# A change to a kernel

A Trainium2 kernel in Tile. Each change is traced through the code before it is run; then its result is given, and at the end why.

## The inputs

From the reference program:

~~~python
D_MODEL = 1024
BATCH = 1
SEQ = 1024
DEPTH = 1
MEM_LEN = 256
NORM_EPS = 1e-6
MASK_VALUE = -1e30
TINY = 1e-30
HG_HEADS = 4
HG_DK = 128
HG_DV = 128
HG_WIDTH = HG_HEADS * HG_DK
HG_VWIDTH = HG_HEADS * HG_DV
HG_CHUNK = 64
DA_HEADS = 4
DA_DK = 64
DA_DV = 2 * DA_DK
DA_WIDTH = DA_HEADS * 2 * DA_DK
DA_VWIDTH = DA_HEADS * DA_DV
Q_BLOCK = 128
ALIBI_MAX_BIAS = 8.0
RW_HEADS = 8
RW_HEAD = 64
RW_WIDTH = RW_HEADS * RW_HEAD
RW_DECAY_RANK = 64
RW_A_RANK = 64
RW_GATE_RANK = 128
RW_COLS = 3 * RW_WIDTH + RW_DECAY_RANK + RW_A_RANK + RW_GATE_RANK
RW_GN_EPS = 64e-5
RW_SPLITS = (RW_WIDTH, 2 * RW_WIDTH, 3 * RW_WIDTH, 3 * RW_WIDTH + RW_DECAY_RANK,
             3 * RW_WIDTH + RW_DECAY_RANK + RW_A_RANK)
N_BRANCH = 3
BRANCH_WIDTH = 512
OFF_HG_F = HG_WIDTH
OFF_HG_I = 2 * HG_WIDTH
OFF_HG_G = OFF_HG_I + HG_VWIDTH
OFF_DA_Q = OFF_HG_G + HG_VWIDTH
OFF_DA_K = OFF_DA_Q + DA_WIDTH
OFF_DA_V = OFF_DA_K + DA_WIDTH
OFF_RW = OFF_DA_V + DA_VWIDTH
XA_HEADS = 4
D_FF = 2816
~~~

The reference program's inputs, by name, type and shape:

~~~text
x: float32 [1, 1024, 1024]
mem: float32 [1, 256, 1024]
norm_mix_g: float32 [1, 1024]
w_in: float32 [1, 1024, 8448]
b_gate: float32 [1, 3072]
hgrn_lb_param: float32 [1, 512]
hgrn_norm_g: float32 [1, 512]
diff_lambda: float32 [1, 4, 64]
diff_subln_g: float32 [1, 128]
rwkv_mu: float32 [1, 1792]
rwkv_w0: float32 [1, 512]
rwkv_w_up: float32 [1, 64, 512]
rwkv_a0: float32 [1, 512]
rwkv_a_up: float32 [1, 64, 512]
rwkv_g_up: float32 [1, 128, 512]
rwkv_k_k: float32 [1, 512]
rwkv_k_a: float32 [1, 512]
rwkv_r_k: float32 [1, 8, 64]
rwkv_ln_g: float32 [1, 512]
rwkv_ln_b: float32 [1, 512]
w_branch: float32 [1, 3, 512, 1024]
w_out: float32 [1, 1024, 1024]
norm_xa_g: float32 [1, 1024]
norm_mem_g: float32 [1, 1024]
xa_wq: float32 [1, 1024, 1024]
xa_wkv: float32 [1, 1024, 2048]
xa_wo: float32 [1, 1024, 1024]
norm_ffn_g: float32 [1, 1024]
ffn_w_up: float32 [1, 1024, 5632]
ffn_conv_w: float32 [1, 3, 2816]
ffn_conv_b: float32 [1, 2816]
ffn_w_down: float32 [1, 2816, 1024]
final_norm_g: float32 [1024]
~~~

## The kernel

This version passes the check below. Parts that the changes do not touch are left out, as marked.

~~~python
import itertools
import math
from contextlib import ExitStack
import numpy as np
import concourse.bacc as _bacc
import concourse.bass as bass
import concourse.tile as tile
from concourse import mybir
from concourse.bass_utils import run_bass_kernel_spmd
F32 = mybir.dt.float32
F32R = mybir.dt.float32r
U8 = mybir.dt.uint8
BF16 = mybir.dt.bfloat16
AF = mybir.ActivationFunctionType
ALU = mybir.AluOpType
AX = mybir.AxisListType
PSUM = bass.MemoryType.PSUM
P = 128
S = 1024
DM = 1024
NK = 8
# ... lines 22 to 28 stand in the diff
    ("norm_mix_g", 8), ("norm_xa_g", 8), ("norm_mem_g", 8), ("norm_ffn_g", 8), ("b_gate", 24),
    ("hgrn_lb_param", 4), ("hgrn_norm_g", 4), ("diff_subln_g", 1), ("rwkv_mu", 14), ("rwkv_w0", 4),
    ("rwkv_a0", 4), ("rwkv_k_k", 4), ("rwkv_k_a", 4), ("rwkv_r_k", 4), ("rwkv_ln_g", 4), ("rwkv_ln_b", 4),
):
    PROWS[_name] = (_n, _cnt)
    _n += _cnt
NPROWS = _n
def shape_consts():
    f = np.float32
    c = {}
    c["c_ident"] = np.eye(128, dtype=f)
    i = np.arange(128)[:, None] % 64
    t = np.arange(64)[None, :]
    c["c_rwmask"] = np.concatenate([(i < t), (i <= t)], axis=1).astype(f)
    c["c_eye32"] = np.eye(32, dtype=f).reshape(1, 1024)
    head = (np.arange(128)[:, None] // 64 == np.arange(2)[None, :]).astype(f)
    c["c_ind"] = head
    c["c_blk"] = head @ head.T
# ... lines 47 to 59 left out
class K:
    def __init__(self, tc, I, ctx):
        self.tc, self.nc, self.I, self.ctx = tc, tc.nc, I, ctx
    def setup(self):
        nc, tc, I, ctx = self.nc, self.tc, self.I, self.ctx
# ... lines 65 to 72 left out
        with tc.tile_pool(name="rows", bufs=1) as rp:
# ... lines 74 to 90 left out
    def open_w(self, ctx, raw=2, hi=2, lo=2):
        self.wp = ctx.enter_context(self.tc.tile_pool(name="w", bufs=1))
        self.wb = (raw, hi, lo)
    def wsplit(self, src, nk, n, tag=""):
        nc, wp = self.nc, self.wp
        raw = wp.tile([P, nk, n], F32, tag="raw" + tag, name="raw", bufs=self.wb[0])
        nc.sync.dma_start(out=raw, in_=src.rearrange("(k p) n -> p k n", p=P))
        hi = wp.tile([P, nk, n], F32R, tag="whi" + tag, name="whi", bufs=self.wb[1])
        lo = wp.tile([P, nk, n], F32R, tag="wlo" + tag, name="wlo", bufs=self.wb[2])
        nc.scalar.copy(out=hi, in_=raw)
# ... lines 101 to 104 left out
    def job(self, src, evac, xhi, xlo, nk=NK):
        nc = self.nc
        hi, lo = self.wsplit(src, nk, P)
        ps = self.dps.tile([P, 1024], F32, tag="d", name="ps_d")
        for k in range(nk):
            for h in range(2):
                o = ps[:, 512 * h:512 * h + 512]
                nc.tensor.matmul(o, lhsT=hi[:, k, :], rhs=xhi(k, h), start=(k == 0), stop=False)
                yield
                nc.tensor.matmul(o, lhsT=hi[:, k, :], rhs=xlo(k, h), start=False, stop=False)
                yield
            for h in range(2):
# ... lines 117 to 120 left out
                yield
# ... lines 122 to 126 left out
    stream = iter(())
    fed = 0
    def feed(self, n, after):
        with self.tc.issue_after(after.ins):
            for _ in range(n):
                next(self.stream, None)
        self.fed += n
    def upto(self, n):
        while self.fed < n:
            next(self.stream, None)
            self.fed += 1
    def fill(self, n):
        for _ in range(n):
            next(self.stream, None)
        self.fed += n
    def drain(self):
        for _ in self.stream:
            pass
    def norm_tile(self, pool, xt, out, nm):
# ... lines 146 to 149 left out
        nc.gpsimd.tensor_scalar(out=ms, in0=ms, scalar1=1.0 / DM, scalar2=1e-6, op0=ALU.mult, op1=ALU.add)
# ... lines 151 to 163 left out
    def make_hT(self, pool):
# ... lines 165 to 168 left out
        with tc.tile_pool(name="xin", bufs=5) as xp:
            for h in range(2):
                xs = []
                for j in range(4):
                    i = 4 * h + j
                    xt = xp.tile([P, DM], F32, tag="xt", name="xt", bufs=4)
                    nc.sync.dma_start(out=xt, in_=self.I["x"][0, P * i:P * i + P, :])
                    xn = xp.tile([P, DM], F32, tag="xn", name="xn", bufs=6)
                    self.norm_tile(xp, xt, xn, "x")
                    xs.append(xn)
                self.transp_split(xs, "norm_mix_g", self.hT[0][h], self.hT[1][h], 4)
    def w_in(self, c0, n=P):
        return self.I["w_in"][0, :, c0:c0 + n]
    def rwkv(self, o_dram, gate_jobs):
        nc, tc, I = self.nc, self.tc, self.I
        V, A, G, T = nc.vector, nc.scalar, nc.gpsimd, nc.tensor
        with ExitStack() as ctx:
            sp = ctx.enter_context(tc.tile_pool(name="rws", bufs=1))
            bp = ctx.enter_context(tc.tile_pool(name="rwb", bufs=1))
            dp = ctx.enter_context(tc.tile_pool(name="rwd", bufs=2, space=bass.MemoryType.DRAM))
# ... lines 189 to 206 stand in the diff
            for o, n, a, b in ((omu, "rwkv_mu", -1.0, 1.0), (hw0, "rwkv_w0", 0.5, 0.0), (ha0, "rwkv_a0", 0.5, 0.0),
                               (nkk, "rwkv_k_k", -1.0, 0.0), (hkk, "rwkv_k_k", 0.5, 0.0),
                               (hka, "rwkv_k_a", 0.5, 0.0), (cka, "rwkv_k_a", -0.5, 1.0)):
                G.tensor_scalar(out=o, in0=self.pcs(n), scalar1=a, scalar2=b, op0=ALU.mult, op1=ALU.add)
            c2 = 0.5 * math.exp(-0.5)
            hv = (slice(0, 64), slice(64, 128))
            ch = lambda x: x.rearrange("p (c t) -> p c t", t=64)
            halves = (slice(0, 512), slice(512, 1024))
            def tl(tag, shape=None, bufs=1, dt=F32):
                return bp.tile(shape or [P, S], dt, tag=tag, name=tag, bufs=bufs)
            def zjob(c0, mi, out):
                def evac(ps):
                    t1 = tl("t1", [P, S + 1])
                    V.memset(t1[:, 0:1], 0.0)
                    A.activation(out=t1[:, 1:], in_=ps, func=AF.Identity, scale=self.pc("rwkv_mu", mi))
                    V.scalar_tensor_tensor(out=out(), in0=ps, scalar=omu[:, mi:mi + 1], in1=t1[:, 0:S], op0=ALU.mult, op1=ALU.add)
                yield from self.job(self.w_in(OFF_RW + c0), evac, self.hhi, self.hlo)
            def zshift(c0, mi, out):
                for _ in zjob(c0, mi, lambda: out):
                    pass
            def mm2(out, lhsT, rhs, start=True, stop=True):
                for e in range(2):
                    i = T.matmul(out[hv[e]], lhsT=lhsT[hv[e]], rhs=rhs[hv[e]], start=start, stop=stop, tile_position=(64 * e, 64 * e))
                return i
            def turn(src, evac, g0=0, g1=2, n=6):
                for g in range(g0, g1):
                    ps = self.mps.tile([P, 512], F32, tag="m", name="ps_turn")
                    for c in range(8):
                        i = mm2(ps[:, 64 * c:64 * c + 64], src[:, 8 * (g - g0) + c, :], idd)
                    self.feed(n, i)
                    evac(g, ps.rearrange("p (c t) -> p c t", t=64))
            wa_dram = dp.tile([2, 4, P, S], F32, name="wa_dram", bufs=1)
            g_dram = dp.tile([4, P, S], F32, name="g_dram", bufs=1)
            wu = tl("Vt", [P, 2, 512])
# ... lines 241 to 247 stand in the diff
                wuh, wul = wus[:, 0], wus[:, 1]
                A.copy(out=wuh, in_=wu)
                V.tensor_tensor(out=wul, in0=wu, in1=wuh.bitcast(F32), op=ALU.subtract)
                wdad = tl("Y")
                zshift(1536, 12, wdad)
                A.activation(out=wdad[0:64, :], in_=wdad[0:64, :], func=AF.Tanh)
                xs = tl("E", [P, 2, S], dt=F32R)
                for j, (a, b) in enumerate(((hv[0], hv[1]), (hv[1], hv[0]))):
                    A.copy(out=xs[a, j, :], in_=wdad[a, :])
                    V.tensor_tensor(out=xs[b, j, :], in0=wdad[a, :], in1=xs[a, j, :].bitcast(F32), op=ALU.subtract)
                yield
                for p in range(4):
                    for j, (a, bias) in enumerate(((hv[0], hw0), (hv[1], ha0))):
                        cs = slice(P * p, P * p + P)
                        for h, hs in enumerate(halves):
                            ps = self.mps.tile([P, 512], F32, tag="m", name="ps_up")
                            T.matmul(ps, lhsT=wuh[:, j, cs], rhs=xs[:, j, hs], start=True, stop=False)
                            i = T.matmul(ps, lhsT=wul[a, j, cs], rhs=xs[a, j, hs], start=False, stop=True)
# ... lines 266 to 269 left out
            def code_gates():
# ... lines 271 to 273 left out
                V.tensor_scalar(out=sgd, in0=sgd, scalar1=0.5, scalar2=0.5, op0=ALU.mult, op1=ALU.add)
                yield
                for p in range(4):
                    for h, hs in enumerate(halves):
                        ps = self.mps.tile([P, 512], F32, tag="m", name="ps_g")
                        i = T.matmul(ps, lhsT=gup[:, P * p:P * p + P], rhs=sgd[:, hs], start=True, stop=True)
                        self.feed(8, i)
                        g_ = tl(f"o{h + 1}", [P, 512])
                        A.copy(out=g_, in_=ps)
                        nc.sync.dma_start(out=g_dram[p, :, hs], in_=g_)
            Z = [{} for _ in range(4)]
            def zj(p, n):
                c0, mi = {"k": (512, 4), "r": (0, 0), "v": (1024, 8)}[n]
                def new():
                    Z[p][n] = tl(n)
                    return Z[p][n]
                yield from zjob(c0 + P * p, mi + p, new)
            def run(*jobs):
                for j in jobs:
                    for _ in j:
                        pass
            def pre_k(p):
                pp = slice(p, p + 1)
                W = Z[p]
                k_ = W["k"]
                thw, tha = tl("thw"), tl("tha")
# ... lines 300 to 306 stand in the diff
                gin = tl("gin")
                A.activation(out=gin, in_=thw, func=AF.Exp, scale=c2)
                gC = W["gC"] = tl("gC", [P, 16], bufs=2)
                V.tensor_copy(out=gC, in_=gam[:, :, 64])
                sq = tl("tmpa")
# ... lines 312 to 324 stand in the diff
                V.reciprocal(out=rinv, in_=rinv)
                A.activation(out=tha, in_=tha, func=AF.Identity, scale=hka[:, pp], bias=cka[:, pp])
                V.tensor_tensor(out=k_, in0=k_, in1=tha, op=ALU.mult)
                ma = mid_a(p, W)
                next(ma)
                V.tensor_tensor(out=Kt, in0=ch(k_), in1=ch(gin), op=ALU.mult)
                yield
                yield from ma
            def pre_rv(p):
                W = Z[p]
                k_, r_, v_, gam, AR = (W[n] for n in ("k", "r", "v", "gam", "AR"))
                V.tensor_tensor(out=AR[:, :, 1, :], in0=ch(r_), in1=gam[:, :, 1:65], op=ALU.mult)
                V.scalar_tensor_tensor(out=r_, in0=r_, scalar=self.pc("rwkv_r_k", p), in1=k_, op0=ALU.mult, op1=ALU.mult)
                bonus = W["bonus"] = dp.tile([P, S], F32, tag="bonus", name="bonus")
                bv = tl("t1")
                for hs in halves:
                    ps = self.mps.tile([P, 512], F32, tag="m", name="ps_b")
                    i = T.matmul(ps, lhsT=blk, rhs=r_[:, hs], start=True, stop=True)
# ... lines 343 to 345 left out
            def mid_a(p, W):
                AR, B, rinv = W["AR"], W["B"], W["rinv"]
                Ea = tl("Ea", [P, 16, 64])
                for g in range(2):
                    ps = self.mps.tile([P, 512], F32, tag="m", name="ps_pa")
                    for j in range(8):
                        i = mm2(ps[:, 64 * j:64 * j + 64], B[:, 8 * g + j, :], AR[:, 8 * g + j, 0, :])
                    self.feed(8, i)
                    for j in range(8):
                        c = 8 * g + j
                        V.scalar_tensor_tensor(out=Ea[:, c, :], in0=ps[:, 64 * j:64 * j + 64], scalar=rinv[:, c:c + 1],
                                               in1=mask[:, 0:64], op0=ALU.mult, op1=ALU.mult)
                scr = dp.tile([2, 2, 16, 32, 32], F32, tag="scr", name="scr")
                for e in range(2):
                    for b in range(2):
                        a = 64 * e + 32 * b
                        nc.sync.dma_start(out=scr[e, b].rearrange("c i t -> i c t"), in_=Ea[a:a + 32, :, 32 * b:32 * b + 32])
                D, Q, X = tl("thw", [64, 32, 32]), tl("tha", [64, 32, 32]), tl("tmpa", [64, 1024])
                nc.sync.dma_start(out=D, in_=scr.rearrange("e b c i t -> (e b c) i t"))
                nc.sync.dma_start(out=Q.rearrange("p i t -> p (i t)"), in_=I["c_eye32"].to_broadcast([64, 1024]))
                for i in range(31):
                    n, m = i + 1, 31 - i
                    x3 = X[:, 0:n * m].rearrange("p (a b) -> p a b", b=m)
                    V.tensor_tensor(out=x3, in0=Q[:, 0:n, i:i + 1].to_broadcast([64, n, m]),
                                    in1=D[:, i:i + 1, n:32].to_broadcast([64, n, m]), op=ALU.mult)
# ... lines 371 to 388 stand in the diff
                    A.copy(out=Td[a:a + 32], in_=ps3[a:a + 32])
                ps = self.mps.tile([P, 512], F32, tag="m", name="ps_m1")
                ps3 = ps.rearrange("p (c t) -> p c t", t=32)
                for c in range(16):
                    for a in (0, 64):
                        i = T.matmul(ps3[a + 32:a + 64, c, :], lhsT=Ea[a:a + 32, c, 32:64], rhs=Td[a:a + 32, c, :],
                                     start=True, stop=True, tile_position=(a, a + 32))
                self.feed(8, i)
                for a in (0, 64):
                    A.copy(out=M1[a + 32:a + 64], in_=ps3[a + 32:a + 64])
                ps = self.mps.tile([P, 512], F32, tag="m", name="ps_g1")
# ... lines 400 to 410 stand in the diff
                AR, B, Kt, rinv, v_ = W["AR"], W["B"], W["K"], W["rinv"], W["v"]
                Vt, Ktt = W["V"], W["Kt"] = tl("Vt", [P, 16, 64]), tl("Ktt", [P, 16, 64])
                E = W["E"] = tl("E", [P, 16, 320])
                turn(ch(v_), lambda g, ps: A.copy(out=Vt[:, 8 * g:8 * g + 8, :], in_=ps), n=0)
                yield
                turn(AR[:, :, 0, :], lambda g, ps: A.copy(out=E[:, 8 * g:8 * g + 8, 128:192], in_=ps))
                ARc = AR.rearrange("p c j t -> p c (j t)")
                for g in range(4):
                    ps = self.mps.tile([P, 512], F32, tag="m", name="ps_pk")
                    for j in range(4):
                        i = mm2(ps[:, P * j:P * j + P], Kt[:, 4 * g + j, :], ARc[:, 4 * g + j, :])
                    self.feed(6, i)
                    V.tensor_tensor(out=E[:, 4 * g:4 * g + 4, 192:320], in0=ps.rearrange("p (j t) -> p j t", t=128),
                                    in1=mask.unsqueeze(1).to_broadcast([P, 4, P]), op=ALU.mult)
                G.tensor_copy(out=AR[:, :, 0, :], in_=idd.unsqueeze(1).to_broadcast([P, 16, 64]))
                turn(B, lambda g, ps: V.tensor_tensor(out=E[:, 8 * g:8 * g + 8, 0:64], in0=ps,
                                                      in1=rinv[:, 8 * g:8 * g + 8].unsqueeze(2).to_broadcast([P, 8, 64]), op=ALU.mult))
                turn(Kt, lambda g, ps: A.copy(out=Ktt[:, 8 * g:8 * g + 8, :], in_=ps))
                for g in range(2):
                    ps = self.mps.tile([P, 512], F32, tag="m", name="ps_pr")
                    for j in range(8):
                        i = mm2(ps[:, 64 * j:64 * j + 64], B[:, 8 * g + j, :], AR[:, 8 * g + j, 1, :])
                    self.feed(6, i)
                    for j in range(8):
                        c = 8 * g + j
# ... lines 436 to 442 stand in the diff
                    for j in range(8):
                        i = mm2(ps[:, 64 * j:64 * j + 64], E[:, 8 * g + j, 192:256], Vt[:, 8 * g + j, :])
                    self.feed(6, i)
                    A.copy(out=E[:, 8 * g:8 * g + 8, 192:256], in_=ps.rearrange("p (c t) -> p c t", t=64))
                for g in range(4):
                    ps = self.mps.tile([P, 512], F32, tag="m", name="ps_TA")
                    for j in range(4):
                        i = mm2(ps[:, P * j:P * j + P], TT[:, 4 * g + j, :], E[:, 4 * g + j, 128:256])
                    self.feed(6, i)
                    A.copy(out=E[:, 4 * g:4 * g + 4, 128:256], in_=ps.rearrange("p (j t) -> p j t", t=128))
                for g in range(4):
                    ps = self.mps.tile([P, 512], F32, tag="m", name="ps_M")
                    for j in range(4):
                        i = mm2(ps[:, P * j:P * j + P], E[:, 4 * g + j, 128:192], E[:, 4 * g + j, 0:128])
                    self.feed(6, i)
                    V.tensor_tensor(out=ARc[:, 4 * g:4 * g + 4, :], in0=ps.rearrange("p (j t) -> p j t", t=128),
                                    in1=ARc[:, 4 * g:4 * g + 4, :], op=ALU.add)
            def chain(p, W):
                AR, E, Vt, Ktt, gC = (W[n] for n in ("AR", "E", "V", "Kt", "gC"))
                S_ = W["Y"] = tl("Y", [P, 16, 64])
                def outputs(g):
                    ps = self.mps.tile([P, 512], F32, tag="m", name="ps_Y")
                    for j in range(8):
                        c, o = 8 * g + j, ps[:, 64 * j:64 * j + 64]
                        mm2(o, E[:, c, 256:320], Vt[:, c, :], stop=False)
                        i = mm2(o, E[:, c, 64:128], E[:, c, 192:256], start=False, stop=(c == 0))
                        if c:
                            i = mm2(o, AR[:, c, 1, :], S_[:, c, :], start=False)
                    self.feed(6, i)
                    A.copy(out=S_[:, 8 * g:8 * g + 8, :], in_=ps.rearrange("p (c t) -> p c t", t=64))
                for c in range(15):
                    ps = cps.tile([P, 512], F32, tag="c", name="ps_c")[:, 0:64]
                    mm2(ps, Ktt[:, c, :], Vt[:, c, :], stop=False)
                    i = mm2(ps, E[:, c, 0:64], E[:, c, 192:256], start=False, stop=(c == 0))
                    if c:
                        i = mm2(ps, AR[:, c, 0, :], S_[:, c, :], start=False)
                    self.feed(2, i)
                    V.tensor_scalar(out=S_[:, c + 1, :], in0=ps, scalar1=gC[:, c:c + 1], scalar2=None, op0=ALU.mult)
                    if c == 8:
                        outputs(0)
                outputs(1)
            def out(p, W):
                for g in range(2):
                    Y = W["Y"][:, 8 * g:8 * g + 8, :]
                    hs = halves[g]
                    st, st2 = tl("gst", [P, 8]), tl("gst2", [P, 8])
                    V.tensor_reduce(out=st, in_=Y, op=ALU.add, axis=AX.X)
                    G.tensor_scalar(out=st, in0=st, scalar1=-1.0 / 64, scalar2=None, op0=ALU.mult)
                    V.tensor_tensor(out=Y, in0=Y, in1=st.unsqueeze(2).to_broadcast([P, 8, 64]), op=ALU.add)
                    yq = tl("o2", [P, 8, 64])
                    A.activation(out=yq, in_=Y, func=AF.Square)
                    V.tensor_reduce(out=st2, in_=yq, op=ALU.add, axis=AX.X)
                    G.tensor_scalar(out=st2, in0=st2, scalar1=1.0 / 64, scalar2=64e-5, op0=ALU.mult, op1=ALU.add)
# ... lines 496 to 498 left out
                    nc.sync.dma_start(out=bv, in_=W["bonus"][:, hs])
# ... lines 500 to 502 left out
                    G.tensor_tensor(out=o, in0=o, in1=bv, op=ALU.add)
                    g_ = tl("o1", [P, 512])
                    nc.sync.dma_start(out=g_, in_=g_dram[p, :, hs])
                    G.tensor_tensor(out=o, in0=o, in1=g_, op=ALU.mult)
                    nc.sync.dma_start(out=o_dram[p, :, hs], in_=o)
            ng = [0]
            def gates(n):
                js = range(ng[0], ng[0] + n)
                ng[0] += n
                return gate_jobs(js)
            cg, co = code_gates(), codes()
            next(co)
            run(zj(0, "k"))
            self.stream = itertools.chain(zj(0, "r"), zj(0, "v"))
            run(co)
            self.drain()
            self.stream = gates(GA)
            pk = pre_k(0)
            next(pk)
# ... lines 522 to 547 stand in the diff
                    run(pk)
            self.drain()
    def gate_jobs(self, pool, th_dram, js):
        nc = self.nc
        if not hasattr(self, "hb"):
            self.hb = self.cp.tile([P, 24], F32, name="hbgate")
            nc.gpsimd.tensor_scalar(out=self.hb, in0=self.pcs("b_gate"), scalar1=0.5, scalar2=None, op0=ALU.mult)
        for j in js:
            def evac(ps, j=j):
                th = pool.tile([P, S], F32, tag="th", name="th", bufs=1)
                nc.scalar.activation(out=th, in_=ps, func=AF.Tanh, scale=0.5, bias=self.hb[:, j:j + 1])
                nc.sync.dma_start(out=th_dram[j], in_=th)
            yield from self.job(self.w_in(OFF_GATE + P * j), evac, self.hhi, self.hlo)
    def gates(self, *a):
        for _ in self.gate_jobs(*a):
            pass
    def diff_setup(self, sp, tp):
        nc, I = self.nc, self.I
        V, A, G, T = nc.vector, nc.scalar, nc.gpsimd, nc.tensor
# ... lines 567 to 570 left out
        G.tensor_tensor(out=l2, in0=lam[:, 0::2, :], in1=lam[:, 1::2, :], op=ALU.mult)
        ls = tp.tile([P, 2], F32, name="ls")
        V.tensor_reduce(out=ls, in_=l2, op=ALU.add, axis=AX.X)
        A.activation(out=ls, in_=ls, func=AF.Exp)
        self.nlam = sp.tile([P, 1], F32, name="nlam")
        V.tensor_tensor(out=self.nlam, in0=ls[:, 1:2], in1=ls[:, 0:1], op=ALU.subtract)
        V.tensor_scalar(out=self.nlam, in0=self.nlam, scalar1=-0.2, scalar2=None, op0=ALU.add)
        self.subg = sp.tile([P, 1], F32, name="subg")
        G.tensor_scalar(out=self.subg, in0=self.pc("diff_subln_g"), scalar1=0.8, scalar2=None, op0=ALU.mult)
    def diff_head(self, bp, pps, h, o_dram):
        nc, I = self.nc, self.I
        V, A, G, T = nc.vector, nc.scalar, nc.gpsimd, nc.tensor
        def tl(tag, shape=None, bufs=1, dt=F32):
            return bp.tile(shape or [P, S], dt, tag=tag, name=tag, bufs=bufs)
# ... lines 585 to 587 left out
        A.activation(out=qT, in_=self.dense_m(self.w_in(OFF_DA + P * h), self.hhi, self.hlo), func=AF.Copy, scale=0.125)
        A.copy(out=kT, in_=self.dense_m(self.w_in(OFF_DA + 512 + P * h), self.hhi, self.hlo))
        A.copy(out=vT, in_=self.dense_m(self.w_in(OFF_DA + 1024 + P * h), self.hhi, self.hlo))
        Vt = tl("a_V", [P, 8, P], bufs=2)
        for g in range(2):
            ps = self.mps.tile([P, 512], F32, tag="m", name="ps_av")
            for j in range(4):
                T.transpose(ps[:, P * j:P * j + P], vT[:, P * (4 * g + j):P * (4 * g + j) + P], self.ident)
            A.copy(out=Vt[:, 4 * g:4 * g + 4, :], in_=ps.rearrange("p (j v) -> p j v", v=P))
        O = tl("a_O", [P, 8, P])
        for j in range(8):
# ... lines 599 to 601 left out
            for c in range(2):
                p_ = tl(f"a_p{c}", bufs=2 - c)
                for g, a in enumerate(range(0, n, 512)):
                    b = min(n, a + 512)
                    ps = pps.tile([P, 512], F32, tag="s", name="ps_s")
                    T.matmul(ps[:, 0:b - a], lhsT=qT[64 * c:64 * c + 64, P * j:P * j + P], rhs=kT[64 * c:64 * c + 64, a:b], start=True, stop=True)
                    V.tensor_tensor_reduce(out=p_[:, a:b], in0=ps[:, 0:b - a], in1=bias[:, 1024 - n + a:1024 - n + b], op0=ALU.add,
# ... lines 609 to 622 left out
            V.scalar_tensor_tensor(out=pr[0][:, 0:n], in0=pr[1][:, 0:n], scalar=cf, in1=pr[0][:, 0:n], op0=ALU.mult, op1=ALU.add)
            aT = tl("a_aT", [P, 8, P], 2)
            for g in range(0, j + 1, 4):
                m = min(4, j + 1 - g)
                ps = self.mps.tile([P, 512], F32, tag="m", name="ps_at")
                for i in range(m):
                    T.transpose(ps[:, P * i:P * i + P], pr[0][:, P * (g + i):P * (g + i) + P], self.ident)
                A.copy(out=aT[:, g:g + m, :], in_=ps[:, 0:P * m].rearrange("p (i q) -> p i q", q=P))
            ps = self.mps.tile([P, 512], F32, tag="m", name="ps_o")
            for i in range(j + 1):
                T.matmul(ps[:, 0:P], lhsT=aT[:, i, :], rhs=Vt[:, i, :], start=(i == 0), stop=(i == j))
            V.tensor_scalar(out=O[:, j, :], in0=ps[:, 0:P], scalar1=rz[:, 0:1], scalar2=None, op0=ALU.mult)
        sq = tl("a_vT")
        A.activation(out=sq, in_=O.rearrange("p j v -> p (j v)"), func=AF.Square)
        ss = tl("a_ss", [P, 8])
        V.tensor_reduce(out=ss, in_=sq.rearrange("p (j v) -> p j v", v=P), op=ALU.add, axis=AX.X)
        G.tensor_scalar(out=ss, in0=ss, scalar1=1.0 / P, scalar2=1e-6, op0=ALU.mult, op1=ALU.add)
        G.tensor_tensor(out=ss, in0=ss, in1=self.mhalf[:, 0:8], op=ALU.pow)
        G.tensor_tensor(out=O, in0=O, in1=ss.unsqueeze(2).to_broadcast([P, 8, P]), op=ALU.mult)
        o = tl("a_vT")
        for g in range(2):
            ps = self.mps.tile([P, 512], F32, tag="m", name="ps_ot")
            for j in range(4):
                T.transpose(ps[:, P * j:P * j + P], O[:, 4 * g + j, :], self.ident)
            A.activation(out=o[:, 512 * g:512 * g + 512], in_=ps, func=AF.Identity, scale=self.subg)
        nc.sync.dma_start(out=o_dram[h], in_=o)
    def hgrn_setup(self, sp, tp):
        nc, I = self.nc, self.I
        V, A, G, T = nc.vector, nc.scalar, nc.gpsimd, nc.tensor
        p_ = self.pcs("hgrn_lb_param")
        e = tp.tile([P, 4], F32, name="lb_e")
        G.tensor_tensor(out=e, in0=p_, in1=p_, op=ALU.subtract)
        A.activation(out=e, in_=e, func=AF.Exp)
        r = tp.tile([P, 4], F32, name="lb_r")
        V.reciprocal(out=r, in_=e)
        V.tensor_tensor(out=e, in0=e, in1=r, op=ALU.mult)
        self.lb = sp.tile([P, 4], F32, name="lb")
        V.tensor_tensor(out=self.lb, in0=e, in1=e, op=ALU.subtract)
        self.olb = sp.tile([P, 4], F32, name="olb")
        V.tensor_scalar(out=self.olb, in0=self.lb, scalar1=-1.0, scalar2=1.0, op0=ALU.mult, op1=ALU.add)
        self.hgn = sp.tile([P, 4], F32, name="hgn")
        G.tensor_scalar(out=self.hgn, in0=self.pcs("hgrn_norm_g"), scalar1=0.5, scalar2=None, op0=ALU.mult)
        self.reset128 = sp.tile([P, S], BF16, name="reset128")
        G.memset(self.reset128, 1.0)
        G.memset(self.reset128[:, 0::128], 0.0)
        self.lvl = sp.tile([P, 8, P], U8, name="lvl")
        lvf = tp.tile([P, 8, P], F32, name="lvf")
        nc.sync.dma_start(out=lvf, in_=I["c_lvl"])
        V.tensor_copy(out=self.lvl, in_=lvf)
    def hgrn_head(self, bp, pps, h, o_dram):
        nc, I = self.nc, self.I
        V, A, G, T = nc.vector, nc.scalar, nc.gpsimd, nc.tensor
        hh = slice(h, h + 1)
        def tl(tag, shape=None, bufs=1, dt=F32):
            return bp.tile(shape or [P, S], dt, tag=tag, name=tag, bufs=bufs)
        ps = self.dense_m(self.w_in(OFF_HG + 512 + P * h), self.hhi, self.hlo)
        x, e, L, b = tl("h_x"), tl("h_e"), tl("h_L"), tl("h_b")
        A.activation(out=x, in_=ps, func=AF.Copy, scale=-1.0)
        V.tensor_scalar(out=e, in0=x, scalar1=40.0, scalar2=None, op0=ALU.min)
        A.activation(out=e, in_=e, func=AF.Exp)
        A.activation(out=L, in_=e, func=AF.Ln, bias=1.0)
        A.activation(out=e, in_=e, func=AF.Ln, bias=1.0, scale=self.lb[:, hh])
        V.tensor_tensor(out=L, in0=L, in1=x, op=ALU.max)
        V.tensor_tensor(out=b, in0=e, in1=L, op=ALU.subtract)
        V.tensor_scalar(out=b, in0=b, scalar1=math.log(1e-30), scalar2=None, op0=ALU.max)
        V.tensor_tensor_scan(out=b, data0=self.reset128, data1=b, initial=0.0, op0=ALU.mult, op1=ALU.add)
        k_ = tl("h_k")
        V.tensor_tensor(out=k_, in0=x, in1=L, op=ALU.subtract)
        A.activation(out=k_, in_=k_, func=AF.Exp)
        V.tensor_scalar(out=k_, in0=k_, scalar1=self.olb[:, hh], scalar2=None, op0=ALU.mult)
        ps = self.dense_m(self.w_in(OFF_HG + P * h), self.hhi, self.hlo)
        q_ = tl("h_q")
        A.activation(out=q_, in_=ps, func=AF.Tanh, scale=0.5)
        V.scalar_tensor_tensor(out=q_, in0=q_, scalar=1.0, in1=ps, op0=ALU.add, op1=ALU.mult)
        vT = tl("h_x")
        A.copy(out=vT, in_=self.dense_m(self.w_in(OFF_HG + 1024 + P * h), self.hhi, self.hlo))
        Vt = tl("h_V", [P, 8, P])
        for g in range(2):
            ps = self.mps.tile([P, 512], F32, tag="m", name="ps_hv")
            for j in range(4):
                T.transpose(ps[:, P * j:P * j + P], vT[:, P * (4 * g + j):P * (4 * g + j) + P], self.ident)
            A.copy(out=Vt[:, 4 * g:4 * g + 4, :], in_=ps.rearrange("p (j v) -> p j v", v=P))
        b3 = b.rearrange("p (c t) -> p c t", t=P)
        qe, ke, el = tl("h_qe"), tl("h_ke"), tl("h_el", [P, 8])
        A.activation(out=qe, in_=b, func=AF.Exp)
        V.tensor_copy(out=el, in_=qe[:, 127::128])
        G.tensor_tensor(out=qe, in0=qe, in1=q_, op=ALU.mult)
        G.tensor_tensor(out=ke.rearrange("p (c t) -> p c t", t=P), in0=b3[:, :, 127:128].to_broadcast([P, 8, P]), in1=b3, op=ALU.subtract)
        A.activation(out=ke, in_=ke, func=AF.Exp)
        V.tensor_tensor(out=ke, in0=ke, in1=k_, op=ALU.mult)
        kt = tl("h_L", [P, 8, P])
        for g in range(2):
            ps = self.mps.tile([P, 512], F32, tag="m", name="ps_hk")
            for j in range(4):
                T.transpose(ps[:, P * j:P * j + P], ke[:, P * (4 * g + j):P * (4 * g + j) + P], self.ident)
            A.copy(out=kt[:, 4 * g:4 * g + 4, :], in_=ps.rearrange("p (j v) -> p j v", v=P))
        sc = tl("h_sc", [P, 8, P])
        G.memset(sc, 0.0)
        for li, hl in enumerate((64, 32, 16, 8, 4, 2, 1, 0)):
# ... lines 722 to 737 left out
            for g in range(2):
                ps = pps.tile([P, 512], F32, tag="s", name="ps_l")
                for j in range(4):
                    t0 = P * (4 * g + j)
                    T.matmul(ps[:, P * j:P * j + P], lhsT=ml[:, t0:t0 + P], rhs=mr[:, t0:t0 + P], start=True, stop=True)
# ... lines 743 to 746 left out
        for g in range(2):
            po = self.mps.tile([P, 512], F32, tag="m", name="ps_ho")
            for j in range(4):
                c = 4 * g + j
                q = po[:, P * j:P * j + P]
                T.matmul(q, lhsT=sc[:, c, :], rhs=Vt[:, c, :], start=True, stop=(c == 0))
                if c:
                    T.matmul(q, lhsT=qe[:, P * c:P * c + P], rhs=St, start=False, stop=True)
                if c < 7:
                    ps = self.mps.tile([P, 512], F32, tag="m", name="ps_hs")
                    T.matmul(ps[:, 0:P], lhsT=kt[:, c, :], rhs=Vt[:, c, :], start=True, stop=True)
# ... lines 758 to 760 left out
                    else:
                        V.scalar_tensor_tensor(out=Sn, in0=St, scalar=el[:, c:c + 1], in1=ps[:, 0:P], op0=ALU.mult, op1=ALU.add)
                    St = Sn
            A.activation(out=O[:, 4 * g:4 * g + 4, :], in_=po.rearrange("p (j t) -> p j t", t=P), func=AF.Copy, scale=0.5)
        sq = tl("h_e")
        A.activation(out=sq, in_=O.rearrange("p j v -> p (j v)"), func=AF.Square)
        ss = tl("h_ss", [P, 8])
        V.tensor_reduce(out=ss, in_=sq.rearrange("p (j v) -> p j v", v=P), op=ALU.add, axis=AX.X)
        G.tensor_scalar(out=ss, in0=ss, scalar1=1.0 / P, scalar2=1e-6, op0=ALU.mult, op1=ALU.add)
        G.tensor_tensor(out=ss, in0=ss, in1=self.mhalf[:, 0:8], op=ALU.pow)
        G.tensor_tensor(out=O, in0=O, in1=ss.unsqueeze(2).to_broadcast([P, 8, P]), op=ALU.mult)
        ps = self.dense_m(self.w_in(OFF_HG + 1536 + P * h), self.hhi, self.hlo)
        sg = tl("h_ke")
        A.activation(out=sg, in_=ps, func=AF.Tanh, scale=0.5)
        V.scalar_tensor_tensor(out=sg, in0=sg, scalar=1.0, in1=ps, op0=ALU.add, op1=ALU.mult)
        o = tl("h_L")
        for g in range(2):
            ps = self.mps.tile([P, 512], F32, tag="m", name="ps_ht")
            for j in range(4):
                T.transpose(ps[:, P * j:P * j + P], O[:, 4 * g + j, :], self.ident)
            gs = slice(512 * g, 512 * g + 512)
            V.scalar_tensor_tensor(out=o[:, gs], in0=ps, scalar=self.hgn[:, hh], in1=sg[:, gs], op0=ALU.mult, op1=ALU.mult)
        nc.sync.dma_start(out=o_dram[h], in_=o)
    def attn_mixers(self, o_da, o_hg, fill):
        tc = self.tc
        with ExitStack() as ctx:
            sp = ctx.enter_context(tc.tile_pool(name="mxs", bufs=1))
            with tc.tile_pool(name="mxt", bufs=1) as tp:
                self.diff_setup(sp, tp)
                self.hgrn_setup(sp, tp)
# ... lines 791 to 793 left out
            for h in range(4):
                self.diff_head(ap, pps, h, o_da)
                self.hgrn_head(hp, pps, h, o_hg)
                fill(h)
    def memory(self, qk_dram, vo_dram):
        nc, tc, I = self.nc, self.tc, self.I
        V, A, G, T = nc.vector, nc.scalar, nc.gpsimd, nc.tensor
        with ExitStack() as ctx:
            sp = ctx.enter_context(tc.tile_pool(name="mem", bufs=1))
            bp = ctx.enter_context(tc.tile_pool(name="memb", bufs=2))
            mT = [sp.tile([P, NK, 256], F32R, name=f"mT{n}") for n in ("hi", "lo")]
# ... lines 805 to 812 left out
            kv = [sp.tile([P, 16, 256], F32R, name=f"kv{n}") for n in ("hi", "lo")]
            for m in range(16):
# ... lines 815 to 817 left out
                for k in range(NK):
                    T.matmul(o, lhsT=hi[:, k, :], rhs=mT[0][:, k, :], start=(k == 0), stop=False)
                    T.matmul(o, lhsT=hi[:, k, :], rhs=mT[1][:, k, :], start=False, stop=False)
                    T.matmul(o, lhsT=lo[:, k, :], rhs=mT[0][:, k, :], start=False, stop=(k == NK - 1))
                A.copy(out=kv[0][:, m, :], in_=o)
                V.tensor_tensor(out=kv[1][:, m, :], in0=o, in1=kv[0][:, m, :].bitcast(F32), op=ALU.subtract)
            for h in range(4):
                wt = [[None, None], [None, None]]
                for d in range(2):
# ... lines 827 to 831 left out
                    for g in range(2):
                        ps = self.mps.tile([P, 512], F32, tag="m", name="ps_wq")
                        for j in range(4):
                            T.transpose(ps[:, P * j:P * j + P], raw[:, 4 * g + j, :], self.ident)
                        gs = slice(512 * g, 512 * g + 512)
                        A.copy(out=wt[0][d][:, gs], in_=ps)
                        V.tensor_tensor(out=wt[1][d][:, gs], in0=ps, in1=wt[0][d][:, gs].bitcast(F32), op=ALU.subtract)
                qk = bp.tile([P, NK, 256], F32, tag="qk", name="qk", bufs=1)
                for k in range(NK):
# ... lines 841 to 843 left out
                    for d in range(2):
                        for a, b in ((0, 0), (0, 1), (1, 0)):
                            T.matmul(o, lhsT=wt[a][d][:, P * k:P * k + P], rhs=kv[b][:, 2 * h + d, :], start=(n == 0), stop=(n == 5))
# ... lines 847 to 849 left out
            for h in range(4):
                wo = [self.wsplit(I["xa_wo"][0, 256 * h + P * d:256 * h + P * d + P, :], 1, DM) for d in range(2)]
                for t in range(2):
                    vo = bp.tile([P, DM], F32, tag="vo", name="vo")
                    ps = self.dps.tile([P, 1024], F32, tag="d", name="ps_vo")
                    for g in range(2):
                        gs = slice(512 * g, 512 * g + 512)
                        n = 0
                        for d in range(2):
                            for a, b in ((0, 0), (0, 1), (1, 0)):
                                T.matmul(ps[:, gs], lhsT=kv[a][:, 8 + 2 * h + d, P * t:P * t + P], rhs=wo[d][b][:, 0, gs],
                                         start=(n == 0), stop=(n == 5))
                                n += 1
                    A.copy(out=vo, in_=ps)
                    nc.sync.dma_start(out=vo_dram[256 * h + P * t:256 * h + P * t + P, :], in_=vo)
    def tokmajor(self, src, xt, evac, split=False):
        nc = self.nc
        for h, q in [(h, q) for h in range(2) for q in range(4)] if split else [(None, q) for q in range(4)]:
# ... lines 868 to 870 left out
            for i in range(8) if h is None else range(4 * h, 4 * h + 4):
                ps = self.tps.tile([P, 512], F32, tag="t", name="ps_tm")
                o = ps[:, 0:256]
                ts = slice(P * (i % 4), P * (i % 4) + P)
# ... lines 875 to 885 left out
    def norm_g(self, pool, xt, g, out):
# ... lines 887 to 890 left out
        nc.gpsimd.tensor_scalar(out=ms, in0=ms, scalar1=1.0 / DM, scalar2=1e-6, op0=ALU.mult, op1=ALU.add)
        nc.gpsimd.tensor_tensor(out=rs, in0=ms, in1=self.mhalf[:, :1], op=ALU.pow)
        nc.vector.scalar_tensor_tensor(out=out, in0=xt, scalar=rs, in1=g, op0=ALU.mult, op1=ALU.mult)
    def to_T(self, xn, T2, i):
        nc = self.nc
        ts = slice(P * (i % 4), P * (i % 4) + P)
        for g in range(2):
# ... lines 898 to 902 left out
            nc.scalar.copy(out=hi, in_=p3)
# ... lines 904 to 906 left out
    def merge(self, o_dram, th_dram):
        nc, tc, I = self.nc, self.tc, self.I
        V, A, G, T = nc.vector, nc.scalar, nc.gpsimd, nc.tensor
        with ExitStack() as ctx:
            bp = ctx.enter_context(tc.tile_pool(name="mg", bufs=1))
            acc = bp.tile([P, NK, S], F32, name="acc")
            mT = None
            for bi, n in enumerate((2, 1, 0)):
                ohi, olo = (self.actp.tile([P, 4, S], F32R, tag="act", name=t) for t in ("ohi", "olo"))
                if bi == 2:
                    mT = self.halves("mT")
                for k in range(4):
                    raw = bp.tile([P, S], F32, tag="oraw", name="oraw", bufs=2)
                    nc.sync.dma_start(out=raw, in_=o_dram[n, k])
                    A.copy(out=ohi[:, k, :], in_=raw)
                    V.tensor_tensor(out=olo[:, k, :], in0=raw, in1=ohi[:, k, :].bitcast(F32), op=ALU.subtract)
                for m in range(NK):
                    th = bp.tile([P, S], F32, tag="mth", name="mth", bufs=2)
# ... lines 925 to 927 left out
                    if bi == 0:
                        V.scalar_tensor_tensor(out=acc[:, m, :], in0=th, scalar=1.0, in1=ps, op0=ALU.add, op1=ALU.mult)
                        continue
                    V.scalar_tensor_tensor(out=th, in0=th, scalar=1.0, in1=ps, op0=ALU.add, op1=ALU.mult)
                    G.tensor_tensor(out=acc[:, m, :], in0=acc[:, m, :], in1=th, op=ALU.add)
# ... lines 933 to 939 left out
    def trunk(self, mT, qk_dram, vo_dram, xr, bp):
        nc, tc, I = self.nc, self.tc, self.I
        V, A, G, T = nc.vector, nc.scalar, nc.gpsimd, nc.tensor
        def resid(nm, g, T2):
            def f(q, i, o):
                xs = xr[:, i, 256 * q:256 * q + 256]
                V.tensor_tensor(out=xs, in0=o, in1=xs, op=ALU.add)
# ... lines 947 to 955 left out
        def soft(q, i, o):
# ... lines 957 to 964 left out
            for j in range(2):
                T.transpose(ps[:, P * j:P * j + P], p_[:, P * j:P * j + P], self.ident)
            p3 = ps[:, 0:256].rearrange("p (k t) -> p k t", t=P)
            ts = slice(P * (i % 4), P * (i % 4) + P)
            hi, lo = (pT[a][i // 4][:, 2 * q:2 * q + 2, ts] for a in range(2))
            A.copy(out=hi, in_=p3)
# ... lines 971 to 976 left out
    def ffn(self, h3, xr, out):
        nc, tc, I = self.nc, self.tc, self.I
        V, A, G, T = nc.vector, nc.scalar, nc.gpsimd, nc.tensor
        with ExitStack() as ctx:
            sp = ctx.enter_context(tc.tile_pool(name="ffs", bufs=1))
            bp = ctx.enter_context(tc.tile_pool(name="ff", bufs=2))
            hhi, hlo = (lambda k, h: h3[0][h][:, k, :]), (lambda k, h: h3[1][h][:, k, :])
            rows = sp.tile([88, P], F32, name="ffrows")
            nc.sync.dma_start(out=rows[0:66, :], in_=I["ffn_conv_w"].rearrange("l w (r p) -> (l w r) p", p=P))
            nc.sync.dma_start(out=rows[66:88, :], in_=I["ffn_conv_b"].rearrange("l (r p) -> (l r) p", p=P))
            cw = sp.tile([P, 88], F32, name="cw")
            ps = self.mps.tile([P, 512], F32, tag="m", name="ps_cw")
            T.transpose(ps[:, 0:88], rows, self.ident[0:88, 0:88])
            V.tensor_copy(out=cw, in_=ps[:, 0:88])
            g4 = self.gain(sp, I["final_norm_g"].unsqueeze(0))
            col = lambda j, f: cw[:, NFF * j + f:NFF * j + f + 1]
            NG = 2
            for g0 in range(0, NFF, NG):
                acts, wd = [], []
                at = self.actp.tile([P, NG, 2, S], F32R, tag="act", name="ffact")
                for f in range(g0, g0 + NG):
                    pu = self.dense_m(I["ffn_w_up"][0, :, P * f:P * f + P], hhi, hlo)
                    u = bp.tile([P, S + 2], F32, tag="u", name="u", bufs=1)
                    G.memset(u[:, 0:2], 0.0)
                    A.copy(out=u[:, 2:], in_=pu)
                    y = bp.tile([P, S], F32, tag="y", name="y", bufs=2)
                    A.activation(out=y, in_=pu, func=AF.Identity, scale=col(2, f), bias=col(3, f))
                    V.scalar_tensor_tensor(out=y, in0=u[:, 1:S + 1], scalar=col(1, f), in1=y, op0=ALU.mult, op1=ALU.add)
                    V.scalar_tensor_tensor(out=y, in0=u[:, 0:S], scalar=col(0, f), in1=y, op0=ALU.mult, op1=ALU.add)
# ... lines 1006 to 1009 left out
                    A.copy(out=hi, in_=y)
# ... lines 1011 to 1016 left out
                    A.copy(out=wh, in_=raw)
                    G.tensor_tensor(out=wl, in0=raw, in1=wh.bitcast(F32), op=ALU.subtract)
                    wd.append((wh, wl))
                for i in range(8):
                    ts = slice(P * i, P * i + P)
                    for c in range(2):
                        cs = slice(512 * c, 512 * c + 512)
                        ps = self.tps.tile([P, 512], F32, tag="t", name="ps_dn")
                        n = 0
                        for f in range(NG):
                            for a, b in ((0, 0), (0, 1), (1, 0)):
                                T.matmul(ps, lhsT=acts[f][a][:, ts], rhs=wd[f][b][:, cs], start=(n == 0), stop=(n == 3 * NG - 1))
                                n += 1
                        V.tensor_tensor(out=xr[:, i, cs], in0=ps, in1=xr[:, i, cs], op=ALU.add)
                    if g0 + NG == NFF:
                        y = bp.tile([P, S], F32, tag="y", name="fin", bufs=2)
                        self.norm_g(bp, xr[:, i, :], g4, y)
                        nc.sync.dma_start(out=out[0, ts, :], in_=y)
def program(tc, I, O, ctx):
    nc = tc.nc
    b = K(tc, I, ctx)
    b.setup()
    dr = ctx.enter_context(tc.tile_pool(name="dram", bufs=1, space=bass.MemoryType.DRAM))
    o_dram = dr.tile([3, 4, P, S], F32, name="o_dram")
    th = dr.tile([24, P, S], F32, name="th_dram")
    qk = dr.tile([DM, DM], F32, name="qk_dram")
    vo = dr.tile([DM, DM], F32, name="vo_dram")
    with ExitStack() as cw:
        b.open_w(cw)
        with ExitStack() as c1:
# ... lines 1047 to 1051 left out
            b.attn_mixers(o_dram[1], o_dram[0], lambda p: b.gates(gp, th, range(19 + p, 20 + p if p < 3 else 24)))
# ... lines 1053 to 1069 left out
def build(shapes):
    nc = _bacc.Bacc("TRN2", target_bir_lowering=False, num_devices=1)
    I = {n: nc.dram_tensor(n, list(s), mybir.dt.from_np(d), kind="ExternalInput").ap() for n, s, d in shapes}
    O = {"out": nc.dram_tensor("out_0_dram", [1, S, DM], F32, kind="ExternalOutput").ap()}
# ... lines 1074 to 1085 left out
~~~

## The check

Each version is built for the chip and then run in the instruction-level simulator with its race detector on. The run must end, and the outputs must be finite and agree with the reference within bounds. A version can fail by a data race, a semaphore race, a deadlock, NaN or inf, wrong values, a read of memory that it has not written, or a refusal by the build. The simulator fills memory that was never written with NaN and refuses most reads of bytes that still belong to an earlier tile. Tile gives a tile its slot at its first write; tiles of one tag take their slots in the order in which the code first writes them, while other ready work may be reordered; a deadlock over slots is found when the kernel is built.

## Change 1, to the kernel above

~~~diff
--- before.py
+++ after.py
@@ -22,7 +22,7 @@
 OFF_HG, OFF_DA, OFF_RW, OFF_GATE, N_IN = 0, 2048, 3584, 5376, 8448
 D_FF = 2816
 NFF = 22
-GA, GB, GC, F0, FA, FK = 6, 3, 4, 96, 48, 48
+GA, GK, GB, GC, F0, FA, FK = 6, 1, 2, 4, 96, 48, 48
 PROWS = {}
 _n = 0
 for _name, _cnt in (
@@ -189,18 +189,15 @@
             cps = ctx.enter_context(tc.tile_pool(name="rwc", bufs=2, space=PSUM))
             mask = sp.tile([P, P], F32, name="rwmask")
             nc.sync.dma_start(out=mask, in_=I["c_rwmask"])
-            reset = sp.tile([P, S], BF16, name="reset64")
-            G.memset(reset, 1.0)
-            G.memset(reset[:, 0::64], 0.0)
-            ones = sp.tile([P, 1], F32, name="ones")
+            ones = sp.tile([P, 64], F32, name="ones")
             G.memset(ones, 1.0)
             blk = sp.tile([P, P], F32, name="blk")
             nc.sync.dma_start(out=blk, in_=I["c_blk"])
             idd = sp.tile([P, 64], F32, name="idd")
             V.tensor_copy(out=idd[0:64, :], in_=self.ident[0:64, 0:64])
             V.tensor_copy(out=idd[64:128, :], in_=self.ident[64:128, 64:128])
-            Qd = sp.tile([P, 16, 64], F32, name="Qd")
-            G.memset(Qd, 0.0)
+            TT = sp.tile([P, 16, 64], F32, name="TT")
+            G.memset(TT, 0.0)
             d = sp.tile([P, 38], F32, name="rwpar")
             omu, hw0, ha0, nkk, hkk, hka, cka = (d[:, a:b] for a, b in
                                                  ((0, 14), (14, 18), (18, 22), (22, 26), (26, 30), (30, 34), (34, 38)))
@@ -241,7 +238,7 @@
             for h in range(2):
                 nc.sync.dma_start(out=wu[hv[h], 0, :], in_=I["rwkv_w_up"][0])
                 nc.sync.dma_start(out=wu[hv[h], 1, :], in_=I["rwkv_a_up"][0])
-            gup = tl("TT", [P, 512])
+            gup = tl("Kt", [P, 512], bufs=2)
             nc.sync.dma_start(out=gup, in_=I["rwkv_g_up"][0])
             def codes():
                 wus = tl("AR", [P, 2, 2, 512], bufs=2, dt=F32R)
@@ -300,7 +297,9 @@
                 nc.sync.dma_start(out=thw, in_=wa_dram[0, p])
                 nc.sync.dma_start(out=tha, in_=wa_dram[1, p])
                 G.tensor_scalar(out=thw, in0=thw, scalar1=1.0, scalar2=None, op0=ALU.add)
-                V.tensor_tensor_scan(out=thw, data0=reset, data1=thw, initial=0.0, op0=ALU.mult, op1=ALU.add)
+                for c in range(16):
+                    cs = slice(64 * c, 64 * c + 64)
+                    V.tensor_tensor_scan(out=thw[:, cs], data0=ones, data1=thw[:, cs], initial=0.0, op0=ALU.mult, op1=ALU.add)
                 gam = W["gam"] = tl("gam", [P, 16, 65])
                 G.memset(gam[:, :, 0:1], 1.0)
                 A.activation(out=gam[:, :, 1:65], in_=ch(thw), func=AF.Exp, scale=-c2)
@@ -312,13 +311,13 @@
                 A.activation(out=sq, in_=k_, func=AF.Square, scale=self.pc("rwkv_k_k", p))
                 AR = W["AR"] = tl("AR", [P, 16, 2, 64], bufs=2)
                 V.scalar_tensor_tensor(out=AR[:, :, 0, :], in0=ch(k_), scalar=nkk[:, pp], in1=gam[:, :, 0:64], op0=ALU.mult, op1=ALU.mult)
-                B, Kt = W["B"], W["K"] = tl("B", [P, 16, 64]), tl("Kt", [P, 16, 64])
+                B, Kt = W["B"], W["K"] = tl("B", [P, 16, 64], bufs=2), tl("Kt", [P, 16, 64], bufs=2)
                 V.scalar_tensor_tensor(out=B, in0=ch(k_), scalar=hkk[:, pp], in1=ch(gin), op0=ALU.mult, op1=ALU.mult)
                 V.scalar_tensor_tensor(out=B, in0=ch(tha), scalar=1.0, in1=B, op0=ALU.add, op1=ALU.mult)
                 self.fill(FK)
                 ps = self.mps.tile([P, 512], F32, tag="m", name="ps_ss")
                 for c in range(16):
-                    i = mm2(ps[:, c:c + 1], sq[:, 64 * c:64 * c + 64], ones)
+                    i = mm2(ps[:, c:c + 1], sq[:, 64 * c:64 * c + 64], ones[:, 0:1])
                 self.feed(8, i)
                 rinv = W["rinv"] = tl("rinv", [P, 16], bufs=2)
                 V.tensor_scalar(out=rinv, in0=ps[:, 0:16], scalar1=1e-24, scalar2=None, op0=ALU.max)
@@ -371,18 +370,18 @@
                     V.tensor_tensor(out=Q[:, 0:n, n:32], in0=Q[:, 0:n, n:32], in1=x3, op=ALU.add)
                 scr2 = dp.tile([2, 2, 16, 32, 32], F32, tag="scr2", name="scr2")
                 nc.sync.dma_start(out=scr2.rearrange("e b c i t -> (e b c) i t"), in_=Q)
+                yield
                 for e in range(2):
                     for b in range(2):
                         a = 64 * e + 32 * b
-                        nc.sync.dma_start(out=Qd[a:a + 32, :, 32 * b:32 * b + 32], in_=scr2[e, b].rearrange("c i t -> i c t"))
-                yield
+                        nc.sync.dma_start(out=TT[a:a + 32, :, 32 * b:32 * b + 32], in_=scr2[e, b].rearrange("c i t -> i c t"))
                 TM = tl("tmpa", [P, 2, 16, 32])
                 Td, M1 = TM[:, 0], TM[:, 1]
                 ps = self.mps.tile([P, 512], F32, tag="m", name="ps_td")
                 ps3 = ps.rearrange("p (c t) -> p c t", t=32)
                 for c in range(16):
                     for a in (0, 64):
-                        i = T.matmul(ps3[a:a + 32, c, :], lhsT=Qd[a:a + 32, c, 0:32], rhs=idd[a:a + 32, 0:32], start=True, stop=True,
+                        i = T.matmul(ps3[a:a + 32, c, :], lhsT=TT[a:a + 32, c, 0:32], rhs=idd[a:a + 32, 0:32], start=True, stop=True,
                                      tile_position=(a, a))
                 self.feed(8, i)
                 for a in (0, 64):
@@ -400,11 +399,9 @@
                 ps3 = ps.rearrange("p (c t) -> p c t", t=32)
                 for c in range(16):
                     for a in (0, 64):
-                        i = T.matmul(ps3[a:a + 32, c, :], lhsT=M1[a + 32:a + 64, c, :], rhs=Qd[a + 32:a + 64, c, 32:64],
+                        i = T.matmul(ps3[a:a + 32, c, :], lhsT=M1[a + 32:a + 64, c, :], rhs=TT[a + 32:a + 64, c, 32:64],
                                      start=True, stop=True, tile_position=(a + 32, a))
                 self.feed(8, i)
-                TT = W["TT"] = tl("TT", [P, 16, 64])
-                A.copy(out=TT, in_=Qd)
                 for a in (0, 64):
                     A.copy(out=TT[a:a + 32, :, 32:64], in_=ps3[a:a + 32])
             def mid_b(p, W):
@@ -436,7 +433,7 @@
                         V.scalar_tensor_tensor(out=E[:, c, 64:128], in0=ps[:, 64 * j:64 * j + 64], scalar=rinv[:, c:c + 1],
                                                in1=mask[:, 64:128], op0=ALU.mult, op1=ALU.mult)
             def mid_c(p, W):
-                AR, E, TT, Vt = (W[n] for n in ("AR", "E", "TT", "V"))
+                AR, E, Vt = (W[n] for n in ("AR", "E", "V"))
                 ARc = AR.rearrange("p c j t -> p c (j t)")
                 for g in range(2):
                     ps = self.mps.tile([P, 512], F32, tag="m", name="ps_R")
@@ -522,26 +519,31 @@
             run(cg)
             self.fill(F0)
             pre_rv(0)
+            self.stream = itertools.chain(zj(1, "k"), self.stream)
+            self.fill(48)
             run(pk)
             for p in range(4):
                 W = Z[p]
-                self.drain()
                 mb = mid_b(p, W)
                 next(mb)
                 if p < 3:
-                    self.stream = itertools.chain(zj(p + 1, "k"), zj(p + 1, "r"), zj(p + 1, "v"), gates(GB))
+                    self.drain()
+                    pk = pre_k(p + 1)
+                    self.stream = gates(GK)
+                    next(pk)
+                    self.drain()
+                    self.stream = itertools.chain(zj(p + 1, "r"), zj(p + 1, "v"), gates(GB))
                     self.fed = 0
                 else:
-                    self.stream = gates(GC)
+                    self.stream = itertools.chain(self.stream, gates(GC))
                 run(mb)
                 mid_c(p, W)
-                if p < 3:
-                    self.upto(144)
-                    pk = pre_k(p + 1)
-                    next(pk)
                 chain(p, W)
                 if p < 3:
+                    self.upto(96)
                     pre_rv(p + 1)
+                    if p < 2:
+                        self.stream = itertools.chain(zj(p + 2, "k"), self.stream)
                 out(p, W)
                 if p < 3:
                     self.fill(FA)
~~~

### Trace

1. Hunks in order.
   - Constants: `GK` = 1 is added and `GB` goes from 3 to 2.
   - `sp` pool: `reset` is removed, `ones` widens to [P, 64], and `Qd` becomes the persistent `TT`, still memset to 0.
   - `gup` moves from tag `TT` to tag `Kt`, `bufs=2`.
   - The decay scan becomes 16 scans of 64 columns.
   - `B` and `Kt` get two slots; the norm matmul uses `ones[:, 0:1]`.
   - `mid_a`: the `yield` precedes the `scr2` reads, which land in `TT`; the copy `Qd`→`TT` is removed. `mid_c` takes the outer `TT`.
   - Driver: `pre_k(p+1)` moves from after `mid_c(p)` to inside `mid_b(p)`; `k` is streamed one head earlier; `upto(144)` becomes `upto(96)` and moves.

2. Gate indices. Before: 6 + 3·3 + 4 = 19. After: 6 + 3·(1+2) + 4 = 19. `gates(n)` advances `ng[0]` at the call, so no index repeats, and the later `range(19 + p, ...)` still starts at 19. Closed.

3. Scan. `reset` was 0 at columns 0, 64, ..., 960, so the old state restarted there. The new loop covers c = 0 (0:64), c = 7 (448:512) and c = 15 (960:1024), each with `initial=0.0` and a multiplier of 1. `ones` is memset in full, and all shapes are [P, 64]. The same sums result. In-place operation matches element for element. Narrowed for the matmul, `ones[:, 0:1]` gives each half a [64, 1] operand.

4. `TT` contents. Each `TT[64e+32b : +32, :, 32b : 32b+32]` comes from `scr2[e, b]`; these are the diagonal blocks. The upper-right blocks come from `A.copy(out=TT[a:a + 32, :, 32:64], in_=ps3[a:a + 32])`. The lower-left blocks keep the memset zero and no printed line writes them. `ps_td` reads `TT[a:a+32, c, 0:32]` and `ps_g1` reads `TT[a+32:a+64, c, 32:64]`: both diagonal, neither touched by the upper-right copy. So the final matrix equals the old copy plus patch.

5. Is `TT` for head p+1 written while head p still reads it? The reads are in `mid_c(p)`, `TT[:, 4 * g + j, :]`. The writes of p+1 come after the moved `yield`, hence in `run(pk)`, which follows `mid_c(p)`, `chain(p)` and `out(p)`. Had the DMAs stayed before the yield, `next(pk)` inside `mid_b(p)` would have overwritten head p's matrix; the moved `yield` closes this. Tile orders DMA after the matmuls on the same tile. `scr2` is written before the yield and read after it.

6. Generators. `next(pk)` runs `pre_k` to its own yield after `Kt`; `next(ma)` inside has stopped at the sole printed yield of `mid_a`. `run(pk)` then passes through `yield from ma`. Every part runs once.

7. Slots that now overlap with head p.
   - `B`: p+1 is written while `turn(B, ...)` and `ps_pr` still need B(p). Two slots; B(2) needs B(0), last read in `mid_b(0)`.
   - `Kt`: gup, Kt0, then Kt1 takes gup's slot. `run(cg)`, the last reader of `gup`, precedes `pre_k(1)`. Kt2 takes Kt0's slot after `mid_b(0)`.
   - `AR`: wus, AR0, AR1, two slots. AR2 is written in `mid_b(1)`, after `chain(0)`. `rinv` and `gC` have two.
   - `gam`, one slot: last read of p is in `pre_rv(p)`, before. `gin`, `Ea`, `thw`, `tha`, `tmpa`: their users for p end with `run(pk)`, before `mid_b(p)`.
   - `E` is created before the yield in `mid_b` but first written after; `pre_k` uses no `E`. `Vt` is written before and not touched.

8. `k`, `r`, `v` have one slot each. k(1) is chained after `pre_rv(0)`, the last reader of k(0). k(p+2) is chained after `pre_rv(p+1)`. r(p+1) and v(p+1) are set up after `next(mb)`, where `turn(ch(v_), ...)` has taken v(p); r(p) was finished in `pre_rv(p)`. Each `pre_k(p+1)` follows `self.drain()`, so `Z[p+1]["k"]` exists.

9. Is `upto(96)` one call short of v's evac? A job has 8·(4+2) = 48 yields by its printed shape, so v's evac may need call 97. The count by then: `mid_b` after its yield feeds 12+24+12+12+12 = 72; `mid_c` 12+24+24 = 60; `chain` 30+12 = 42. The sum is 174 from `self.fed = 0`. So r and v are evacuated already in `mid_c`, and `upto(96)` does nothing. Closed by the count.

10. Interleaved jobs: `itertools.chain(zj(1, "k"), self.stream)` places a job in front of a possibly suspended gate job. Before `pre_rv(0)` the calls are 48+8+16+64+96 = 232, not a whole number of 48s, so a gate is open: one `ps_d` tile and one `whi`/`wlo` pair. The k job takes a second of each. `open_w` gives two weight slots; the `dps` slot count is left out. With two the k job ends, then the gate resumes, and no third is needed; with one slot k would wait on a gate that comes later. That line is unseen and is the main doubt on slots. The old code always drained before changing streams.

11. Tag `t1` is used by zjob's evac and by `bv` in `pre_rv`. Could a feed in `pre_rv` run an evac between the two halves of `bv`? At that point r and v are done (step 9) and k(p+2) is not yet chained, so only gates, which use `th`, can run. k(1) evacuates in `self.fill(48)`, after `bv`. Closed.

12. Space. Growth: B +4096, Kt +4096, ones +224 (a slot is padded to 32 bytes); less the `TT` tag 4096 and `reset` 2048: net +2272 bytes. The visible live set is about: weights 24576, hT 65536, `rwb` tags about 110980, `sp` 5784, `th` 4096, sum 210972. Against about 212,800 (about 208 KiB, as the Trainium skill gives the usable part) that leaves about 1,830. `ident` 512, `par` 512, `mhalf` 128 and `hb` 96 leave about 580. The tags of `sgd` and of `o`/`bv` in `out` are left out, and one new 2 KiB tag would break the limit. The total cannot be completed; nothing printed exceeds it.

13. Tail, p = 3: no `pre_k`; the remaining stream is joined with `gates(GC)` and the last `self.drain()` finishes it. At p = 2 no k is chained, matching `if p < 2`.

14. Weighing. No certain fault follows from the printed lines. The riskiest new access is `TT` as a single persistent buffer across heads; the `yield` before its DMAs closes it. Remaining doubts are the `dps` slots and the tight space. The forecast is a pass.

Verdict before the run: it passes the check (chance of passing: 79 in 100).

### Result

The version passed the check.

## Why change 1 passed

A near version deadlocked:

~~~text
DeadlockException: Deadlock detected!
Tile tha_2089 (needed by I-2092, InstDMACopy from kernel.py::364) is waiting for a slot of tag 'tha' (without tag= or offset=, a tile's tag is its name) of pool 'rwb' (bufs=1); all of that tag's slots are held by tha_1868.
Tile gin_1891 (needed by I-1892, InstActivation from kernel.py::307) is waiting for a slot of tag 'gin' (without tag= or offset=, a tile's tag is its name) of pool 'rwb' (bufs=1); all of that tag's slots are held by gin_1520.
[cut]
~~~

From that version to this one:

~~~diff
--- before.py
+++ after.py
@@ -239,5 +239,5 @@
                 nc.sync.dma_start(out=wu[hv[h], 0, :], in_=I["rwkv_w_up"][0])
                 nc.sync.dma_start(out=wu[hv[h], 1, :], in_=I["rwkv_a_up"][0])
-            gup = tl("gin", [P, 512])
+            gup = tl("Kt", [P, 512], bufs=2)
             nc.sync.dma_start(out=gup, in_=I["rwkv_g_up"][0])
             def codes():
~~~

The easiest break is `gup`'s slot. `pk = pre_k(0)` and `next(pk)` come before `run(cg)`, and `code_gates` is the reader of `gup`. So nothing that `pre_k(0)` first writes in its first half and that `gup`'s matmuls wait for may need `gup`'s slot.

`gup = tl("Kt", [P, 512], bufs=2)` ensures that: `gup` holds one slot, Kt of head 0 takes the other, and Kt of head 1 reuses the first after `run(cg)`. Before the change, tag `TT` was safe because `TT` was first written after the yield, in `run(pk)`.

The near version put `gup` in the one-slot tag `gin`. The message has gin_1891 waiting on gin_1520, likely `gup`, for the Exp that writes `gin`. `B` needs `gin` and reads `tha`, so tha_1868 stays held and the eye DMA into `Q`, tha_2089, waits too. The part naming what keeps `gup`'s matmuls back is cut. Likely their `ps_g` tiles queue in tag `m` behind `ps_pa`, which needs `B`. The rule is Tile's, from the check's text: tiles of one tag are first written in code order.

On a chip. No chip run of this version is shown, and a pass in the simulator leaves that open.

The trace in hindsight. The forecast was right. Step 7 decided it: gup, Kt0, Kt1 in two slots, with `run(cg)` ahead of `pre_k(1)`. It did not spell out that `next(pk)` precedes `run(cg)`, and step 14 ranked `TT` as riskiest instead. The recounts hold: 19 gates, 232 calls, 72 + 60 + 42 = 174, net +2272 bytes, 210972 visible. Steps 10 and 12 rested on left-out lines: the `dps` slot count and the missing tags. The pass settles both for this build: the interleaved jobs found their slots and the tiles fit.

To carry over. When a tile moves to another tile's tag, find its last reader in the code and check that no earlier-written code first writes that tag beyond its slots. With generators, follow the driver's `next` and `run` calls for that order.
